# A change to a kernel

A Trainium2 kernel in Tile. Each change is traced through the code before it is run; then its result is given, and at the end why.

## The inputs

From the reference program:

~~~python
D_MODEL = 1024
BATCH = 1
SEQ = 256
DEPTH = 2
N_A = DEPTH // 2
N_B = DEPTH - N_A
N_HEADS = 8
HEAD_DIM = D_MODEL // (2 * N_HEADS)
V_DIM = 2 * HEAD_DIM
CONV_WIDTH = 3
N_GROUPS = 4
EXPERTS_PER_GROUP = 4
N_EXPERTS = N_GROUPS * EXPERTS_PER_GROUP
TOP_K = 2
D_EXPERT = D_MODEL // 2
Q_BLOCK = 128
EPS = 1e-6
NEG_INF = -1e30
kernel_name = "yoco_shortconv_diffattn_hmoe_adaln"
_drawn_inputs = setup_inputs
def setup_inputs(seed: int = 0) -> dict:
    key = jax.random.key(seed)
    ks = iter(jax.random.split(key, 40))
    D = D_MODEL
    f32 = jnp.float32
    def nrm(shape, s):
        return jax.random.normal(next(ks), shape, f32) * s
    return {
        "x": nrm((BATCH, SEQ, D), 1.0),
        "c": nrm((BATCH, D), 1.0),
        "mod_w": nrm((DEPTH, D, 6 * D), 0.5 * D ** -0.5),
        "mod_b": nrm((DEPTH, 6 * D), 0.02),
        "norm_mix_g": 1.0 + nrm((DEPTH, D), 0.02),
        "norm_ffn_g": 1.0 + nrm((DEPTH, D), 0.02),
        "conv_in_w": nrm((N_A, D, 3 * D), D ** -0.5),
        "conv_w": nrm((N_A, CONV_WIDTH, D), CONV_WIDTH ** -0.5),
        "conv_b": nrm((N_A, D), 0.02),
        "conv_out_w": nrm((N_A, D, D), D ** -0.5),
        "kv_mod_w": nrm((D, 2 * D), 0.5 * D ** -0.5),
        "kv_mod_b": nrm((2 * D,), 0.02),
        "kv_norm_g": 1.0 + nrm((D,), 0.02),
        "kv_w": nrm((D, 2 * D), D ** -0.5),
        "q_w": nrm((N_B, D, D), D ** -0.5),
        "lam_q1": nrm((N_B, HEAD_DIM), 0.1),
        "lam_k1": nrm((N_B, HEAD_DIM), 0.1),
        "lam_q2": nrm((N_B, HEAD_DIM), 0.1),
        "lam_k2": nrm((N_B, HEAD_DIM), 0.1),
        "subln_g": 1.0 + nrm((N_B, V_DIM), 0.02),
        "o_w": nrm((N_B, D, D), D ** -0.5),
        "router_group_w": nrm((DEPTH, D, N_GROUPS), D ** -0.5),
        "router_group_b": nrm((DEPTH, N_GROUPS), 0.01),
        "router_exp_w": nrm((DEPTH, D, N_EXPERTS), D ** -0.5),
        "router_exp_b": nrm((DEPTH, N_EXPERTS), 0.01),
        "exp_w1": nrm((DEPTH, N_EXPERTS, D, D_EXPERT), D ** -0.5),
        "exp_w3": nrm((DEPTH, N_EXPERTS, D, D_EXPERT), D ** -0.5),
        "exp_w2": nrm((DEPTH, N_EXPERTS, D_EXPERT, D), D_EXPERT ** -0.5),
        "final_norm_g": 1.0 + nrm((D,), 0.02),
    }
def setup_inputs(seed=0):
    import zlib
    import numpy as np
    out = dict(_drawn_inputs(seed))
    spreads = {}
    factors = {'norm_mix_g': 3.212,
     'norm_ffn_g': 3.769,
     'conv_b': 6.073,
     'kv_mod_b': 5.704,
     'kv_norm_g': 8.0,
     'lam_q1': 4.506,
     'lam_k1': 5.762,
     'lam_q2': 4.751,
     'lam_k2': 8.0,
     'subln_g': 7.807,
     'router_group_b': 6.49,
     'router_exp_b': 7.587,
     'final_norm_g': 2.743}
    for name, (base, spread) in spreads.items():
        noise = np.random.default_rng([zlib.crc32(name.encode()), seed]).standard_normal(out[name].shape)
        drawn = base * np.exp(spread * noise) if base else spread * noise
        out[name] = __import__('jax').numpy.asarray(drawn.astype(out[name].dtype))
    for name, factor in factors.items():
        out[name] = (out[name] * factor).astype(out[name].dtype)
    return out
~~~

## The kernel

This version passes the check below. Parts that the changes do not touch are left out, as marked.

~~~python
import math
from contextlib import ExitStack
import concourse.bass as bass
import concourse.tile as tile
from concourse import mybir
from concourse._compat import with_exitstack
from concourse.masks import make_identity
F32 = mybir.dt.float32
FR = mybir.dt.float32r
BF16 = mybir.dt.bfloat16
I32 = mybir.dt.int32
ALU = mybir.AluOpType
AF = mybir.ActivationFunctionType
AX = mybir.AxisListType
PSUM = bass.MemoryType.PSUM
D = 1024
S = 256
K = 8
NH = 8
NE = 16
CAP = 64
EPS = 1e-6
LAMBDA_INIT = 0.8 - 0.6 * math.exp(-0.3)
NW = 15
NT = 11
LA = 3
OV = 3, 6
@with_exitstack
def tile_yoco_trunk(ctx: ExitStack, tc: tile.TileContext,
                    x, c, mod_w, mod_b, norm_mix_g, norm_ffn_g, conv_in_w, conv_w, conv_b,
                    conv_out_w, kv_mod_w, kv_mod_b, kv_norm_g, kv_w, q_w, lam_q1, lam_k1,
                    lam_q2, lam_k2, subln_g, o_w, router_group_w, router_group_b,
                    router_exp_w, router_exp_b, exp_w1, exp_w3, exp_w2, final_norm_g, out):
    nc = tc.nc
    PE, V, A, G = nc.tensor, nc.vector, nc.scalar, nc.gpsimd
    const = ctx.enter_context(tc.tile_pool(name="const", bufs=1))
    wp = ctx.enter_context(tc.tile_pool(name="wp", bufs=NW))
    bigp = ctx.enter_context(tc.tile_pool(name="bigp", bufs=4))
    rowp = ctx.enter_context(tc.tile_pool(name="rowp", bufs=2))
    p2k = ctx.enter_context(tc.tile_pool(name="p2k", bufs=NT))
    p1 = ctx.enter_context(tc.tile_pool(name="p1", bufs=1))
    sm = ctx.enter_context(tc.tile_pool(name="sm", bufs=1))
    acc = ctx.enter_context(tc.tile_pool(name="acc", bufs=8, space=PSUM))
    ctx.enter_context(tc.manual_schedule())
    def ps(name):
        return acc.tile([128, 512], F32, name=name, tag="acc")
    def hi_part(hi, a):
        A.activation(hi, a, AF.Copy)
    def lo_part(eng, lo, a, hi):
        eng.tensor_tensor(lo, a, hi.bitcast(F32), op=ALU.subtract)
    def t2k(name, dt=F32, n=512):
        return p2k.tile([128, n], dt, name=name, tag="t2k")
    def pk(w):
        return w.rearrange("(p k) f -> p k f", p=128)
    def kp(w):
        return w.rearrange("(k p) f -> p k f", p=128)
    def half(h):
        return slice(512 * h, 512 * h + 512)
    stream = []
    def add(*ks, n=2):
        for i in range(n):
            for key, src in ks:
                m = src.shape[1] // n
                stream.append((key, i * m, src[:, i * m:i * m + m]))
    def mod_chunk(l, v, h):
        add((("mod", l, v, h), pk(mod_w[l][:, half(2 * v + h)])))
    def pair(l, n, last=False):
        es = (2 * n, 2 * n + 1)
        add(*((("w1", l, e), pk(exp_w1[l, e])) for e in es))
        add(*((("w3", l, e), pk(exp_w3[l, e])) for e in es), n=4 if last else 2)
        if last:
            for h in range(2):
                add(*((("w2", l, e, h), pk(exp_w2[l, e])[:, :, half(h)]) for e in es), n=2 + 2 * h)
        else:
            add(*((("w2", l, e), pk(exp_w2[l, e])) for e in es))
    for v in range(2):
        for h in range(2):
            mod_chunk(0, v, h)
    CIN = [(blk, j) for j in range(2) for blk in "cvb"]
# ... lines 80 to 91 left out
    for h in range(4):
        add((("kv", h), pk(kv_w[:, half(h)])))
        if h < 2:
            mod_chunk(1, 0, h)
            if h == 1:
                mod_chunk(1, 1, 0)
        else:
            mod_chunk(1, (1, 2)[h - 2], (1, 0)[h - 2])
    for h, vs in enumerate((((2, 1),), ((3, 0), (3, 1)))):
# ... lines 101 to 110 left out
    where, size, tiles = {}, {}, {}
    for i, (key, k0, src) in enumerate(stream):
        where[key, k0] = i
        size[key] = src.shape[1]
    nxt = [0]
    part = [None, 2048]
    def upto(n):
        while nxt[0] < min(n, len(stream)):
            key, k0, src = stream[nxt[0]]
            kn, fn = src.shape[1:]
            if kn * fn < 2048:
                if part[1] == 2048:
                    part[:] = [wp.tile([128, 2048], F32, name="w"), 0]
                w = part[0][:, part[1]:part[1] + kn * fn].rearrange("p (n f) -> p n f", n=kn)
                part[1] += kn * fn
            else:
                w = wp.tile([128, kn, fn], F32, name="w")
            nc.sync.dma_start(w, src)
            tiles[key, k0] = w
            nxt[0] += 1
    def W(key, k, n=1):
        k0 = k - k % size[key]
        upto(where[key, k0] + 1)
        w = tiles[key, k0]
        return w[:, k - k0, :] if n == 1 else w[:, k - k0:k - k0 + n, :]
    prepared, order = {}, []
    def prepare(n):
        while len(prepared) < min(n, len(order)):
            kk = order[len(prepared)]
            w = W(*kk)
            hi, lo = t2k("whi", FR), t2k("wlo", FR)
            hi_part(hi, w)
            lo_part(V if kk[1] % 4 == 1 and kk[0] not in (("q", 1), ("o", 0), ("o", 1)) else G, lo, w, hi)
            prepared[kk] = hi, lo
    def parts(key, k):
        prepare(order.index((key, k)) + LA)
        return prepared[key, k]
    class Proj:
        def __init__(self, key, xh, xl, across, name):
            self.key, self.xh, self.xl, self.across = key, xh, xl, across
            self.p = [ps(name), ps(name)]
            if across:
                for p in self.p:
                    PE.matmul(p, lhsT=zero.to_broadcast([128, 128]), rhs=zero.to_broadcast([128, 512]),
                              start=True, stop=False)
        def step(self, k, tts=(0, 1)):
            wh, wl = parts(self.key, k)
            xh, xl = self.xh(k), self.xl(k)
            for i, (w, x) in enumerate(((wh, xh), (wh, xl), (wl, xh))):
                first, last = k + i == 0, k + i == K + 1
                if self.across:
                    for b in range(4):
                        PE.matmul(self.p[b // 2][:, 256 * (b % 2):256 * (b % 2) + 256],
                                  lhsT=w[:, 128 * b:128 * b + 128], rhs=x,
                                  start=False, stop=last and b % 2 == 1)
                else:
                    for tt in tts:
                        PE.matmul(self.p[tt], lhsT=x[:, 128 * tt:128 * tt + 128], rhs=w,
                                  start=first, stop=last)
    xs = const.tile([128, 2, D], F32, name="xs")
    for tt in range(2):
        nc.sync.dma_start(xs[:, tt], x[0, 128 * tt:128 * tt + 128, :])
    R = const.tile([42, 512], F32, name="R")
# ... lines 174 to 185 left out
    ident = const.tile([128, 128], F32, name="ident")
    make_identity(nc, ident)
    neghalf = const.tile([128, 16], F32, name="neghalf")
    G.memset(neghalf, -0.5)
    sel4 = const.tile([128, 1], F32, name="sel4")
# ... lines 191 to 193 left out
    zero = const.tile([128, 1], BF16, name="zero")
    G.memset(zero, 0.0)
    ones = const.tile([128, 128], F32, name="ones")
    G.memset(ones, 1.0)
    iot = const.tile([128, 128], F32, name="iot")
    G.iota(iot, pattern=[[1, 128]], base=0, channel_multiplier=0,
           allow_small_or_imprecise_dtypes=True)
    tri = const.tile([128, 128], F32, name="tri")
# ... lines 202 to 204 left out
    low4 = const.tile([128, 4, 4], F32, name="low4")
# ... lines 206 to 208 left out
    tmp = wp.tile([128, 2048], F32, name="w")
# ... lines 210 to 217 left out
    rb = const.tile([128, 2, 20], F32, name="rb")
# ... lines 219 to 230 left out
    Rc = const.tile([128, K, 21], F32, name="Rc")
    V.tensor_copy(Rc, pcol[:, 0:21 * K].rearrange("p (k v) -> p k v", k=K))
    cact = const.tile([128, K], F32, name="cact")
    A.activation(cact, Rc[:, :, 20], AF.Silu)
    def gemv_pe(key):
        p = ps("pg")
        for i in range(2):
            for j in range(4):
                PE.matmul(p[32 * j:32 * j + 32], lhsT=cact[:, 4 * i + j:4 * i + j + 1].to_broadcast([128, 32]), rhs=W(key, 4 * i + j),
                          start=i == 0, stop=i == 1)
        g = t2k("gsb")
        A.activation(g, p, AF.Copy)
        return g, sel4
    def gemv_v(key):
        g = t2k("gsb")
        def op(k):
            if k == 0:
                V.tensor_scalar(g, W(key, 0), cact[:, 0:1], None, op0=ALU.mult)
            else:
                V.scalar_tensor_tensor(g, W(key, k), cact[:, k:k + 1], g, op0=ALU.mult, op1=ALU.add)
        def add_bias(r):
            V.scalar_tensor_tensor(g[0:42], R, ident[0:42, r:r + 1], g[0:42], op0=ALU.mult, op1=ALU.add)
        return g, ones[:, 0:1], op, add_bias
    waiting, running, ready = [], [], []
    def step(n):
        for _ in range(n):
# ... lines 257 to 271 left out
    def finish(age=0):
        while ready and ready[0][1] >= age:
            ready.pop(0)[0].finish()
    def tick(n):
        step(n)
        for t in ready:
            t[1] += 1
        finish(3)
    class Cols:
        def __init__(self, keys):
            self.keys, self.pc = list(keys), None
            self.part = []
        def next_key(self):
            return self.keys[len(self.part)]
        def finish(self):
            if self.pc is None:
                self.pc = sm.tile([128, K], F32, name="pcs", bufs=4)
                self.h = 0
            g, s = self.part[self.h]
            p = ps("pc")
            rng = slice(64 * self.h, 64 * self.h + 64)
            for k in range(K):
                PE.matmul(p[rng, k:k + 1], lhsT=g[:, k::8], rhs=s, start=True, stop=True)
            V.tensor_copy(self.pc[rng], p[rng, 0:K])
            self.h += 1
    class Row:
        def __init__(self, l, v):
            self.l, self.v = l, v
            self.row = rowp.tile([128, D], F32, name="row")
            self.part, self.h = [], 0
        def next_key(self):
            return "mod", self.l, self.v, len(self.part)
        def bias(self, h):
            return 12 * self.l + 2 * self.v + h
        def finish(self):
            g, s = self.part[self.h]
            p = ps("pr")
            if s is sel4:
                row_bias(p, self.bias(self.h), start=True, stop=False)
            PE.matmul(p, lhsT=s.to_broadcast([128, 128]), rhs=g, start=s is not sel4, stop=True)
            A.activation(self.row[:, half(self.h)], p, AF.Copy)
            self.h += 1
    def pe_start(task):
        task.part.append(gemv_pe(task.next_key()))
    def at_once(task):
        pe_start(task)
        task.finish()
    def mod_cols(l, v):
        return Cols([("mod", l, v, h) for h in range(2)])
    def shift_scale(prefix, csh, csc, v, gidx):
        sh = const.tile([128, K], F32, name=prefix + "sh")
        V.tensor_add(sh, csh.pc, Rc[:, :, v])
        gsc = const.tile([128, K], F32, name=prefix + "gs")
        V.scalar_tensor_tensor(gsc, csc.pc, 1.0, Rc[:, :, v + 1], op0=ALU.add, op1=ALU.add)
        V.tensor_mul(gsc, gsc, Rc[:, :, gidx])
        return sh, gsc
    def row_bias(p, r, **kw):
        PE.matmul(p, lhsT=ident[0:42, r:r + 1].to_broadcast([42, 128]), rhs=R, **kw)
    class Norm:
        def __init__(self):
            self.ss = sm.tile([128, 2, 2], F32, name="ss", bufs=2)
        def square(self, tt, h):
            A.activation(t2k("sq"), xs[:, tt, half(h)], AF.Square, accum_out=self.ss[:, tt, h:h + 1])
        def rstd(self):
            ms = sm.tile([128, 2], F32, name="ms", bufs=2)
            V.tensor_add(ms, self.ss[:, :, 0], self.ss[:, :, 1])
            V.tensor_scalar(ms, ms, 1.0 / D, EPS, op0=ALU.mult, op1=ALU.add)
            rstd = sm.tile([128, 2], F32, name="rstd", bufs=2)
            G.tensor_tensor(rstd, ms, neghalf[:, 0:2], op=ALU.pow)
            return rstd
        def apply(self):
            rstd = self.rstd()
            xn = bigp.tile([128, 2, D], F32, name="xn", tag="big")
            V.tensor_scalar(xn[:, 0], xs[:, 0], rstd[:, 0:1], None, op0=ALU.mult)
            A.activation(xn[:, 1], xs[:, 1], AF.Copy, scale=rstd[:, 1:2])
            return xn
    def transposed(xn, k2):
        p = ps("ph")
        for kk in range(2):
            for tt in range(2):
                PE.transpose(p[:, 256 * kk + 128 * tt:256 * kk + 128 * tt + 128],
                             xn[:, tt, 2 * k2 + kk::8], ident)
        return p
    def pairs(p):
        return p.rearrange("p (k t) -> p k t", k=2)
    def modulate(h, mod, k, on_v, src=None):
        sh, gsc = mod
        src = h if src is None else src
        if on_v:
            V.tensor_scalar(h, src, gsc[:, k:k + 1], sh[:, k:k + 1], op0=ALU.mult, op1=ALU.add)
        else:
            A.activation(h, src, AF.Identity, scale=gsc[:, k:k + 1], bias=sh[:, k:k + 1])
    def split(xh, xl, x, eng):
        hi_part(xh, x)
        lo_part(eng, xl, x, xh)
    def route(l, hT, fill):
        lp = ps("lp")
        for i in range(2):
            for j in range(4):
                PE.matmul(lp[32 * j:32 * j + 32, 0:S], lhsT=rw[:, l, 4 * i + j, :],
                          rhs=hT[:, 4 * i + j, :], start=i == 0, stop=i == 1)
        lq = p2k.tile([128, S], F32, name="lq", tag="t2k")
        V.tensor_copy(lq, lp[:, 0:S])
        lt = ps("lt")
        for tt in range(2):
            PE.transpose(lt[:, 128 * tt:128 * tt + 128], lq[:, 128 * tt:128 * tt + 128], ident)
        fill()
        lg = sm.tile([128, 2, 20], F32, name="lg")
        V.tensor_reduce(lg, lt[:, 0:S].rearrange("p (t j n) -> p t n j", t=2, j=4)[:, :, 0:20],
                        axis=AX.X, op=ALU.add)
        V.tensor_add(lg, lg, rb[:, None, l, :].to_broadcast([128, 2, 20]))
        r4 = lg.rearrange("p t (g e) -> p (t g) e", e=4)
        b4 = [128, 10, 4, 4]
        mine, other = r4[:, :, :, None].to_broadcast(b4), r4[:, :, None, :].to_broadcast(b4)
        ahead = p1.tile(b4, F32, name="ahead", tag="ohc", bufs=4)
        tie = p1.tile(b4, F32, name="tie", tag="ohc", bufs=4)
        V.tensor_tensor(ahead, other, mine, op=ALU.is_gt)
        V.tensor_tensor(tie, other, mine, op=ALU.is_equal)
        V.tensor_mul(tie, tie, low4[:, None, :, :].to_broadcast(b4))
        V.tensor_add(ahead, ahead, tie)
        rank = sm.tile([128, 2, 20], F32, name="rank")
        V.tensor_reduce(rank.rearrange("p t (g e) -> p (t g) e", e=4), ahead, axis=AX.X, op=ALU.add)
        ohg = sm.tile([128, 2, 4], F32, name="ohg")
        V.tensor_scalar(ohg, rank[:, :, 0:4], 1.0, None, op0=ALU.is_lt)
        sel = sm.tile([128, 3, NE], F32, name="sel")
        for t in range(2):
            V.scalar_tensor_tensor(sel[:, t].rearrange("p (g e) -> p g e", g=4),
                                   rank[:, t, 4:20].rearrange("p (g e) -> p g e", g=4), 2.0,
                                   ohg[:, t, :, None].to_broadcast([128, 4, 4]),
                                   op0=ALU.is_lt, op1=ALU.mult)
        pp = ps("pp")
        PE.matmul(pp[:, 0:32], lhsT=tri, rhs=sel[:, 0:2].rearrange("p t e -> p (t e)"),
                  start=True, stop=False)
        PE.matmul(pp[:, 16:32], lhsT=ones, rhs=sel[:, 0], start=False, stop=True)
        fill()
        m5 = sm.tile([128, 10, 1], F32, name="m5")
        V.tensor_reduce(m5, r4, axis=AX.X, op=ALU.max)
        ex = sm.tile([128, 2, 20], F32, name="ex")
        e4 = ex.rearrange("p t (g e) -> p (t g) e", e=4)
        V.tensor_sub(e4, r4, m5.to_broadcast([128, 10, 4]))
        A.activation(ex, ex, AF.Exp)
        if l == 0:
            A.activation(lsum, lsum, AF.Exp)
        posm = sm.tile([128, 2, NE], F32, name="posm")
        V.scalar_tensor_tensor(posm.rearrange("p t e -> p (t e)"), pp[:, 0:32], 1.0,
                               sel[:, 0:2].rearrange("p t e -> p (t e)"), op0=ALU.add, op1=ALU.mult)
        V.tensor_scalar(posm, posm, -1.0, None, op0=ALU.add)
        G.tensor_tensor(sel[:, 2], sel[:, 0], sel[:, 1], op=ALU.add)
        def weights():
            V.scalar_tensor_tensor(ex[:, :, 4:20], rank[:, :, 4:20], 2.0, ex[:, :, 4:20],
                                   op0=ALU.is_lt, op1=ALU.mult)
            den = sm.tile([128, 2, 5], F32, name="den")
            V.tensor_reduce(den.rearrange("p t g -> p (t g)"), e4, axis=AX.X, op=ALU.add)
            V.reciprocal(den, den)
            V.tensor_mul(ohg, ohg, den[:, :, 1:5])
            V.tensor_mul(ohg, ohg, den[:, :, 0:1].to_broadcast([128, 2, 4]))
            comb = sm.tile([128, 2, NE], F32, name="comb")
            c4 = [128, 2, 4, 4]
            V.tensor_mul(comb.rearrange("p t (g e) -> p t g e", g=4),
                         ex[:, :, 4:20].rearrange("p t (g e) -> p t g e", g=4),
                         ohg[:, :, :, None].to_broadcast(c4))
            return comb
        return posm, weights, sel[:, 2]
    def most(tot):
        pp = ps("pp")
        PE.matmul(pp[:, 0:16], lhsT=ones, rhs=tot, start=True, stop=True)
        cnt = sm.tile([128, 1], F32, name="cnt")
        V.tensor_reduce(cnt, pp[:, 0:16], axis=AX.X, op=ALU.max)
        cnti = sm.tile([128, 1], I32, name="cnti")
        V.tensor_copy(cnti, cnt)
        return cnti
    class Gather:
        def __init__(self, m, xhl, posm, comb, mod):
            self.m, self.xhl, self.comb, self.mod = m, xhl, comb, mod
            self.oh = p1.tile([128, 2, 4, CAP], FR, name="ohe")
            for tt in range(2):
                V.tensor_tensor(self.oh[:, tt], iot[:, None, 0:CAP].to_broadcast([128, 4, CAP]),
                                posm[:, tt, 4 * m:4 * m + 4][:, :, None].to_broadcast([128, 4, CAP]),
                                op=ALU.is_equal)
            self.xg = bigp.tile([128, K, 4 * CAP], F32, name="xg", tag="big")
        def part(self, k4):
            for k2 in range(2 * k4, 2 * k4 + 2):
                p = ps("pgx")
                for kk in range(2):
                    k, i = 2 * k2 + kk, 0
                    for tt in range(2):
                        for x in self.xhl:
                            PE.matmul(p[:, 256 * kk:256 * kk + 256], lhsT=x[:, tt, k::8],
                                      rhs=self.oh[:, tt].rearrange("p e s -> p (e s)"),
                                      start=i == 0, stop=i == 3)
                            i += 1
                for kk in range(2):
                    k = 2 * k2 + kk
                    modulate(self.xg[:, k], self.mod, k, kk == 0, p[:, 256 * kk:256 * kk + 256])
        def back(self):
            oh = self.oh.bitcast(F32)
            self.st = p2k.tile([128, 2, S], FR, name="sct", tag="t2k")
            self.cs = sm.tile([128, 2], F32, name="cs", bufs=2)
            p, pc = ps("psc"), ps("pcs")
            for i in range(2):
                o = [oh[:, tt, 2 * i:2 * i + 2].rearrange("p e s -> p (e s)") for tt in range(2)]
                for tt in range(2):
                    PE.transpose(p[:, 256 * i + 128 * tt:256 * i + 128 * tt + 128], o[tt], ident)
                e = 4 * self.m + 2 * i
                for tt in range(2):
                    PE.matmul(pc[:, 2 * i:2 * i + 2], lhsT=o[tt], rhs=self.comb[0][:, tt, e:e + 2],
                              start=tt == 0, stop=tt == 1)
            A.activation(self.st, p.rearrange("p (i t) -> p i t", i=2), AF.Copy)
            for i in range(2):
                r = slice(64 * i, 64 * i + 64)
                A.activation(self.cs[r], pc[r, i:4:2], AF.Copy)
    def moe_up(l, n, xg, nm, mid=None):
        es = (2 * n, 2 * n + 1)
        p = ps("p" + nm)
        for k in range(K):
            for i in range(2):
                c = 64 * (2 * (n % 2) + i)
                PE.matmul(p[64 * i:64 * i + 64], lhsT=xg[:, k, c:c + 64],
                          rhs=W((nm, l, es[i]), k), start=k == 0, stop=k == K - 1)
            if k == 3 and mid is not None:
                mid()
        return p
    def moe_hid(pw1, pw3):
        s = t2k("silu")
        A.activation(s, pw1, AF.Silu)
        V.tensor_mul(s, s, pw3)
        return s
    def moe_hid_T(hid):
        p = ps("pht")
        for k in range(4):
            PE.transpose(p[:, 128 * k:128 * k + 128], hid[:, k::4], ident)
        hT = p2k.tile([128, 4, 128], F32, name="hidT", tag="t2k")
        A.activation(hT, p.rearrange("p (k s) -> p k s", k=4), AF.Copy)
        return hT
    def moe_down(l, n, hT, cs, row, st):
        es = (2 * n, 2 * n + 1)
        ys = []
        py = [ps("py") for _ in range(2)]
        last = l == 1 and n == 7
        for h, k in [(h, k) for h in range(2) for k in range(4)]:
            for i in range(2):
                w = W(("w2", l, es[i], h), k) if last else W(("w2", l, es[i]), k)[:, half(h)]
                PE.matmul(py[h][64 * i:64 * i + 64], lhsT=hT[:, k, 64 * i:64 * i + 64],
                          rhs=w, start=k == 0, stop=k == 3)
            if last and (h, k) == (1, 1):
                moe_scatter(ys, st, then1, (0,))
            if k == 3:
                y = t2k("y")
                V.scalar_tensor_tensor(y, py[h], cs[:, n % 2:n % 2 + 1], row[:, half(h)],
                                       op0=ALU.mult, op1=ALU.mult)
                if n == 7:
                    ys.append((y,))
                else:
                    ys.append((t2k("yh", FR), t2k("yl", FR)))
                    split(*ys[h], y, G)
        return ys, st
    def moe_scatter(ys, st, then=None, hs=(0, 1)):
        for h in hs:
            for tt in range(2):
                p = ps("psx")
                sel = st[:, 128 * tt:128 * tt + 128]
                if len(ys[h]) == 1:
                    PE.matmul(p, lhsT=sel.bitcast(F32), rhs=ys[h][0], start=True, stop=True)
                else:
                    for i, v in enumerate(ys[h]):
                        PE.matmul(p, lhsT=sel, rhs=v, start=i == 0, stop=i == 1)
                V.tensor_add(xs[:, tt, half(h)], xs[:, tt, half(h)], p)
                if then is not None:
                    then(tt, h)
    def moe_overflow(l, xhl, posm, comb, cnti, sh, gsc, row):
        v = nc.values_load(cnti[0:1, 0:1], min_val=0, max_val=S)
        with tc.If(v > CAP):
            with tc.For_i(0, NE, 1) as ei:
                pc = sm.tile([128, 2, 1], F32, name="ovp")
                cc = sm.tile([128, 2, 1], F32, name="ovc")
                V.tensor_copy(pc, posm[:, :, bass.ds(ei, 1)])
                V.tensor_copy(cc, comb[:, :, bass.ds(ei, 1)])
                pb = sm.tile([128, 2, 1], F32, name="ovb")
                oh = p1.tile([128, 2, 128], FR, name="ovo", tag="ohe")
                sc = p1.tile([128, 2, 128], F32, name="ovs", tag="ohc", bufs=4)
                xg = wp.tile([128, K, 128], F32, name="w")
                st = p2k.tile([128, S], F32, name="ovst", tag="t2k")
                wt = wp.tile([128, 2 * D], F32, name="w")
                wt2 = wp.tile([128, D], F32, name="w")
                shd = p2k.tile([128, 2, 128], F32, name="ovsl", tag="t2k")
                s, hd = shd[:, 0], shd[:, 1]
                y = t2k("ovy0"), t2k("ovy1")
                for b in range(2):
                    lo = CAP + 128 * b
                    V.tensor_scalar(pb, pc, float(-lo), None, op0=ALU.add)
                    for tt in range(2):
                        V.tensor_scalar(oh[:, tt], iot[:, 0:128], pb[:, tt], None, op0=ALU.is_equal)
                        V.tensor_scalar(sc[:, tt], oh[:, tt].bitcast(F32), cc[:, tt], None, op0=ALU.mult)
                    for k4 in range(2):
                        p = ps("ovg")
                        for kk in range(4):
                            for i, a in enumerate(xhl):
                                for tt in range(2):
                                    PE.matmul(p[:, 128 * kk:128 * kk + 128],
                                              lhsT=a[:, tt, 4 * k4 + kk::8], rhs=oh[:, tt],
                                              start=i + tt == 0, stop=i + tt == 2)
                        for kk in range(4):
                            k = 4 * k4 + kk
                            V.tensor_scalar(xg[:, k], p[:, 128 * kk:128 * kk + 128],
                                            gsc[:, k:k + 1], sh[:, k:k + 1],
                                            op0=ALU.mult, op1=ALU.add)
                    p = ps("ovt")
                    for tt in range(2):
                        PE.transpose(p[:, 128 * tt:128 * tt + 128], sc[:, tt], ident)
                    V.tensor_copy(st, p[:, 0:S])
                    py = [ps("ovy"), ps("ovy")]
                    for fb in range(4):
                        fs = slice(128 * fb, 128 * fb + 128)
                        w1 = wt[:, 0:D].rearrange("p (k f) -> p k f", k=K)
                        w3 = wt[:, D:2 * D].rearrange("p (k f) -> p k f", k=K)
                        w2 = wt2
                        nc.sync.dma_start(w1, exp_w1[l, bass.ds(ei, 1), :, fs].rearrange(
                            "e (p k) f -> p (e k) f", p=128))
                        nc.sync.dma_start(w3, exp_w3[l, bass.ds(ei, 1), :, fs].rearrange(
                            "e (p k) f -> p (e k) f", p=128))
                        nc.sync.dma_start(w2, exp_w2[l, bass.ds(ei, 1), fs, :].rearrange(
                            "e p f -> p (e f)"))
                        p = ps("ovh")
                        for j, w in enumerate((w1, w3)):
                            for k in range(K):
                                PE.matmul(p[:, 128 * j:128 * j + 128], lhsT=w[:, k, :],
                                          rhs=xg[:, k, :], start=k == 0, stop=k == K - 1)
                        A.activation(s, p[:, 0:128], AF.Silu)
                        V.tensor_mul(hd, s, p[:, 128:256])
                        for h in range(2):
                            PE.matmul(py[h], lhsT=hd, rhs=w2[:, half(h)],
                                      start=fb == 0, stop=fb == 3)
                    for h in range(2):
                        V.tensor_mul(y[h], py[h], row[:, half(h)])
                    for h in range(2):
                        for tt in range(2):
                            p = ps("ovsx")
                            PE.matmul(p, lhsT=st[:, 128 * tt:128 * tt + 128], rhs=y[h],
                                      start=True, stop=True)
                            V.tensor_add(xs[:, tt, half(h)], xs[:, tt, half(h)], p)
    def moe(l, norm, sh, gsc, row, fill, then):
        xn = norm.apply()
        fill()
        hT = bigp.tile([128, K, S], F32, name="hT", tag="big")
        for k2 in range(K // 2):
            p = transposed(xn, k2)
            for kk in range(2):
                modulate(hT[:, 2 * k2 + kk], (sh, gsc), 2 * k2 + kk, kk == 0, p[:, 256 * kk:256 * kk + 256])
        xhl = [bigp.tile([128, 2, D], FR, name=n, tag="big") for n in ("xh", "xl")]
        for h in range(2):
            split(*(v[:, :, half(h)] for v in xhl), xn[:, :, half(h)], G)
        posm, comb, tot = route(l, hT, fill)
        comb = [comb]
        gs = {}
        def gather(n, stage):
            if n > 6:
                return
            if stage == 0:
                gs[n] = gs[n + 1] = Gather(n // 2, xhl, posm, comb, (sh, gsc))
            gs[n].part(stage)
        def rest():
            gather(0, 1)
            comb[0] = comb[0]()
        gather(0, 0)
        late = None
        for n in range(8):
            last = l == 1 and n == 7
            if last:
                upto(len(stream))
            g = gs[n]
            pw1 = moe_up(l, n, g.xg, "w1", rest if n == 0 else None)
            if n in (5, 6):
                fill()
            if last and late is not None:
                moe_scatter(*late)
            pw3 = moe_up(l, n, g.xg, "w3")
            hid = moe_hid(pw1, pw3)
            if late is not None and not last:
                moe_scatter(*late)
            if n == 0:
                fill()
                g.back()
            hT = moe_hid_T(hid)
            gather(n - n % 2 + 2, n % 2)
            late = moe_down(l, n, hT, g.cs, row, g.st[:, n % 2])
            if n % 2 and n < 7:
                gs[n + 1].back()
            if n == max(0, OV[l] - 2):
                cnti = most(tot)
            if l == 0 and n == 7:
                prepare(len(prepared) + 3)
            if n == OV[l]:
                moe_scatter(*late)
                late = None
                upto(len(stream) if l else where[("w1", l, 2 * n + 2), 0] + NW - 3)
                moe_overflow(l, xhl, posm, comb[0], cnti, sh, gsc, row)
        moe_scatter(*late, then, (1,) if l == 1 else (0, 1))
    norm = Norm()
    for tt in range(2):
        for h in range(2):
            norm.square(tt, h)
    xn = norm.apply()
    hT = bigp.tile([128, K, S], F32, name="hT", tag="big")
    for k2 in range(K // 2):
        A.activation(hT[:, 2 * k2:2 * k2 + 2], pairs(transposed(xn, k2)), AF.Copy)
    csh, csc = mod_cols(0, 0), mod_cols(0, 1)
    for t in (csh, csc):
        for _ in range(2):
            at_once(t)
    order.extend((("cin", *c), k) for c in CIN for k in range(K))
    order.extend((("cout", h), k) for h in range(2) for k in range(K))
    prepare(2)
    amod = shift_scale("a0", csh, csc, 0, 14)
    hTh, hTl = (bigp.tile([128, K, S], FR, name=n, tag="big") for n in ("hTh", "hTl"))
    for k in range(0, K + 2, 2):
        if k < K:
            for kk in (k, k + 1):
                modulate(hT[:, kk], amod, kk, True)
            hi_part(hTh[:, k:k + 2], hT[:, k:k + 2])
        if k > 0:
            lo_part(V, hTl[:, k - 2:k], hT[:, k - 2:k], hTh[:, k - 2:k])
    rw = const.tile([128, 2, K, 32], F32, name="rw")
    G.memset(rw, 0.0)
# ... lines 695 to 697 left out
    lsum = const.tile([128, 2], F32, name="lsum")
    V.tensor_mul(lamv[:, 0:4:2], lamv[:, 0:4:2], lamv[:, 1:4:2])
    V.tensor_reduce(lsum, lamv[:, 0:4:2], axis=AX.X, op=ALU.add)
    pcv = ps("pcv")
    PE.transpose(pcv[:, 0:33], C33, ident[0:33, 0:33])
    cw = const.tile([128, 33], F32, name="cw")
# ... lines 704 to 706 left out
    waiting.extend(t for t in (rowa, csh, csc) for _ in range(2))
    yT = bigp.tile([128, K, S], F32, name="yT", tag="big")
    yTh, yTl = hTh, hTl
    for i, (blk, j) in enumerate(CIN):
        if blk == "c":
            czs = bigp.tile([128, 2, 4, S], F32, name="czs", tag="big")
            cs, zs = czs[:, 0], czs[:, 1]
        pr = Proj(("cin", blk, j), lambda k: hTh[:, k], lambda k: hTl[:, k], True, "pci")
        for k in range(K):
# ... lines 716 to 719 left out
        for b2 in range(2):
            pv = pr.p[b2].rearrange("p (b t) -> p b t", b=2)
            bs = slice(2 * b2, 2 * b2 + 2)
            if blk == "c":
                A.activation(cs[:, bs], pv, AF.Copy)
            elif blk == "v":
                V.tensor_mul(zs[:, bs], pv, cs[:, bs])
                for b in (2 * b2, 2 * b2 + 1):
                    ch = 4 * j + b
                    zc = cs[:, b]
                    V.tensor_scalar(zc, zs[:, b], cw[:, 16 + ch:17 + ch],
                                    cw[:, 24 + ch:25 + ch], op0=ALU.mult, op1=ALU.add)
                    for d in (1, 2):
                        t = 2 - d
                        V.scalar_tensor_tensor(zc[:, d:S], zs[:, b, 0:S - d], cw[:, 8 * t + ch:8 * t + ch + 1],
                                               zc[:, d:S], op0=ALU.mult, op1=ALU.add)
            else:
                V.tensor_mul(yT[:, 4 * j + 2 * b2:4 * j + 2 * b2 + 2], pv, cs[:, bs])
    for k in (4, 6):
        split(yTh[:, k:k + 2], yTl[:, k:k + 2], yT[:, k:k + 2], V)
    def residual(p, row, norm, tt, h):
        t = t2k("t")
        V.tensor_mul(t, p, row.row[:, half(h)])
        (V if h else G).tensor_tensor(xs[:, tt, half(h)], xs[:, tt, half(h)], t, op=ALU.add)
        norm.square(tt, h)
    step(100)
    finish()
    sh, gsc = shift_scale("f0", csh, csc, 3, 16)
    rowf = Row(0, 5)
    waiting.append(rowf)
# ... lines 750 to 755 left out
        for tt in range(2):
# ... lines 757 to 763 left out
    def fill0():
        if fl:
            fl.pop(0)()
# ... lines 767 to 770 left out
    order.extend((("o", h), k) for h in range(2) for k in range(6, 8))
    moe(0, norm, sh, gsc, rowf.row, fill0, normB.square)
    xn = normB.apply()
    hh, hl = (bigp.tile([128, K, S], FR, name=n, tag="big") for n in ("hh", "hl"))
    qh = wp.tile([128, K, S], F32, name="w")
    ph = [transposed(xn, k2) for k2 in range(K // 2)]
    kvh = []
    for k2 in range(K // 2 + 1):
        if k2 < K // 2:
            kvh.append(pairs(t2k("kvh")))
            for kk in range(2):
                modulate(kvh[k2][:, kk], kvmod, 2 * k2 + kk, True, ph[k2][:, 256 * kk:256 * kk + 256])
            hi_part(hh[:, 2 * k2:2 * k2 + 2], kvh[k2])
        if k2 > 0:
            ks = slice(2 * k2 - 2, 2 * k2)
            lo_part(V, hl[:, ks], kvh[k2 - 1], hh[:, ks])
    kT = bigp.tile([128, NH, S], F32, name="kT", tag="big")
    vv = bigp.tile([128, 2, D], F32, name="vv", tag="big")
    scratch = wp.tile([128, 2048], F32, name="w")
# ... lines 790 to 799 left out
    waiting.extend(t for t in (csh, csc, rowa, fsh) for _ in range(2))
    for j in range(4):
        pr = Proj(("kv", j), lambda k: hh[:, k], lambda k: hl[:, k], j < 2, "pkv")
        for k in range(K):
            pr.step(k)
            tick(1 + k % 2 if j < 3 else 1)
            if j == 0 and k < K // 2:
                A.activation(qh[:, 2 * k:2 * k + 2], pairs(ph[k]), AF.Copy)
            if (j, k) == (3, 0):
                while len(csc.part) < 2:
                    step(1)
                finish()
                qmod = shift_scale("a1", csh, csc, 6, 15)
                for kk in range(K):
                    modulate(qh[:, kk], qmod, kk, kk % 3 != 2)
            if j == 3:
# ... lines 816 to 827 left out
    nlam = sm.tile([128, 1], F32, name="nlam")
    V.scalar_tensor_tensor(nlam, lsum[:, 1:2], -LAMBDA_INIT, lsum[:, 0:1], op0=ALU.add, op1=ALU.subtract)
    subc = sm.tile([128, 1], F32, name="subc")
    V.tensor_scalar(subc, cw[:, 32:33], 1.0 - LAMBDA_INIT, None, op0=ALU.mult)
    qT = wp.tile([128, NH, S], F32, name="w")
# ... lines 833 to 835 left out
    def q_chunk(j):
        return Proj(("q", j), lambda k: hh[:, k], lambda k: hl[:, k], True, "pq")
    def q_done(j, pr):
        for u in range(2):
            h = 4 * j + 2 * u
            A.activation(qT[:, h:h + 2], pr.p[u].rearrange("p (b t) -> p b t", b=2), AF.Copy)
    biases = {}
    def head_bias(h):
        biases[h] = p1.tile([128, S], F32, name="bias", tag="ohc", bufs=4)
        G.tensor_scalar(biases[h], dist, 2.0 ** (-8.0 * (h + 1) / NH), None, op0=ALU.mult)
    def scores(h):
        scs[h] = ps("psc0"), ps("psc1")
        for qb in (1, 0):
            for i, p in enumerate(scs[h]):
                PE.matmul(p[:, cols[qb]], lhsT=qT[64 * i:64 * i + 64, h, 128 * qb:128 * qb + 128],
                          rhs=kT[64 * i:64 * i + 64, h, 0:128 * (qb + 1)], start=True, stop=True)
    def biased(h):
        pr = prb[:, h % 2]
        st = sts[h] = sm.tile([128, 4, 4], F32, name="sms", bufs=4)
        for qb in (1, 0):
            for i, p in enumerate(scs[h]):
                V.tensor_tensor_reduce(pr[:, i, cols[qb]], p[:, cols[qb]], biases[h][:, S - 128 * (qb + 1):S],
                                       scale=0.125, scalar=-3.0e38, op0=ALU.add, op1=ALU.max,
                                       accum_out=st[:, 0, 2 * qb + i:2 * qb + i + 1])
        V.tensor_scalar(st[:, 1], st[:, 0], -1.0, None, op0=ALU.mult)
    def exps(h):
        pr, st = prb[:, h % 2], sts[h]
        for qb in (1, 0):
            for i in range(2):
                c = 2 * qb + i
                A.activation(pr[:, i, cols[qb]], pr[:, i, cols[qb]], AF.Exp, bias=st[:, 1, c:c + 1],
                             accum_out=st[:, 2, c:c + 1])
    def combine(h):
        pr, st = prb[:, h % 2], sts[h]
        V.reciprocal(st[:, 3], st[:, 2])
        V.scalar_tensor_tensor(st[:, 1, 0:2], st[:, 3, 1:4:2], nlam, st[:, 2, 0:4:2], op0=ALU.mult, op1=ALU.mult)
        for qb in (1, 0):
            V.scalar_tensor_tensor(pr[:, 0, cols[qb]], pr[:, 1, cols[qb]], st[:, 1, qb:qb + 1],
                                   pr[:, 0, cols[qb]], op0=ALU.mult, op1=ALU.add)
    def probs_T(h):
        p = ps("paT")
        for b in range(3):
            PE.transpose(p[:, 128 * b:128 * b + 128], prb[:, h % 2, 0, 128 * b:128 * b + 128], ident)
        aT = p2k.tile([128, 3, 128], F32, name="aT", tag="t2k")
        A.activation(aT, p[:, 0:384].rearrange("p (b q) -> p b q", b=3), AF.Copy)
        aTs[h] = aT
    def attend(h):
        aT = aTs[h]
        po = pos[h] = ps("poo")
        hs = slice(128 * h, 128 * h + 128)
        PE.matmul(po[:, 0:128], lhsT=aT[:, 2], rhs=vv[:, 0, hs], start=True, stop=True)
        PE.matmul(po[:, 128:256], lhsT=aT[:, 0], rhs=vv[:, 0, hs], start=True, stop=False)
        PE.matmul(po[:, 128:256], lhsT=aT[:, 1], rhs=vv[:, 1, hs], start=False, stop=True)
        o = ons[h] = p1.tile([128, 2, 128], F32, name="on", tag="ohc", bufs=4)
        for t in range(2):
            A.activation(o[:, t], po[:, 128 * t:128 * t + 128], AF.Square,
                         scale=sts[h][:, 3, 2 * t:2 * t + 1], accum_out=sts[h][:, 0, t:t + 1])
    def head_rstd(h):
        st = sts[h]
        V.tensor_scalar(st[:, 0, 0:2], st[:, 0, 0:2], 1.0 / 128, EPS, op0=ALU.mult, op1=ALU.add)
        G.tensor_tensor(st[:, 1, 2:4], st[:, 0, 0:2], neghalf[:, 0:2], op=ALU.pow)
        G.tensor_tensor(st[:, 0, 2:4], st[:, 1, 2:4], st[:, 3, 0:4:2], op=ALU.mult)
    def head_norm(h):
        for t in range(2):
            A.activation(ons[h][:, t], pos[h][:, 128 * t:128 * t + 128], AF.Copy,
                         scale=sts[h][:, 0, 2 + t:3 + t])
    def head_T(h):
        p = ps("pot")
        for t in range(2):
            PE.transpose(p[:, 128 * t:128 * t + 128], ons[h][:, t], ident)
        V.tensor_scalar(oT[:, h], p[:, 0:S], subc, None, op0=ALU.mult)
    def head_hi(h):
        hi_part(oTh[:, h], oT[:, h])
    def head_lo(h):
        lo_part(V, oTl[:, h], oT[:, h], oTh[:, h])
    def when(f, h):
        if 0 <= h < NH:
            f(h)
# ... lines 914 to 956 left out
    sh, gsc = shift_scale("f1", fsh, fsc, 9, 17)
    for h in range(2):
        for tt in range(2):
# ... lines 960 to 963 left out
    frow = rowp.tile([128, D], F32, name="row")
    def final_row(h):
        p = ps("pf")
        row_bias(p, 38 + h, start=True, stop=True)
        A.activation(frow[:, half(h)], p, AF.Copy)
    fl1 = [lambda: (pe_start(rowf), pe_start(rowf)), rowf.finish, lambda: None, rowf.finish,
           lambda: final_row(0), lambda: final_row(1)]
    def fill1():
        if fl1:
            fl1.pop(0)()
    ss = sm.tile([128, 2, 2], F32, name="ss", bufs=2)
    ms = sm.tile([128, 2], F32, name="ms", bufs=2)
    def then1(tt, h):
# ... lines 977 to 982 left out
        rstd = sm.tile([128, 2], F32, name="rstd", bufs=2)
# ... lines 984 to 988 left out
        o = bigp.tile([128, 2, D], F32, name="xo", tag="big")
# ... lines 990 to 996 left out
_INS = ['x', 'c', 'mod_w', 'mod_b', 'norm_mix_g', 'norm_ffn_g', 'conv_in_w', 'conv_w', 'conv_b',
# ... lines 998 to 1000 left out
_OUTS = [((1, 256, 1024), 'float32')]
def kernel(**inputs):
# ... lines 1003 to 1009 left out
    for name in _INS:
        a = _np.ascontiguousarray(inputs[name])
        arrays[f"in_{name}_dram"] = a
        args.append(nc.dram_tensor(f"in_{name}_dram", a.shape, _mybir.dt.from_np(a.dtype),
                                   kind="ExternalInput").ap())
    for i, (shape, dtype) in enumerate(_OUTS):
        args.append(nc.dram_tensor(f"out_{i}_dram", shape, _mybir.dt.from_np(_np.dtype(dtype)),
# ... lines 1017 to 1022 left out
~~~

## The check

Each version is built for the chip and then run in the instruction-level simulator with its race detector on. The run must end, and the outputs must be finite and agree with the reference within bounds. A version can fail by a data race, a semaphore race, a deadlock, NaN or inf, wrong values, a read of memory that it has not written, or a refusal by the build. The simulator fills memory that was never written with NaN and refuses most reads of bytes that still belong to an earlier tile. Tile gives a tile its slot at its first write; tiles of one tag take their slots in the order in which the code first writes them, while other ready work may be reordered; a deadlock over slots is found when the kernel is built. The race detector takes semaphore waits and drains, with what follows from them, as order. Queue order serves between TensorE's matmuls and transposes, except in the row-tile case below; on another engine it does not order a compute instruction's write after an earlier compute instruction's read, whatever the distance. It also counts as data races, when nothing orders them, two engines on one PSUM bank and 32-partition quadrant, reads included; two matmuls from different row tiles of one tiling mode into one bank and quadrant; and two Pool instructions in which different Q7 cores both read or both write the same 16 partitions, the cores being counted from each operand's start partition. A wait on an engine's compute instruction covers its earlier compute instructions. Most reads of SBUF or PSUM bytes last written under another tensor's name are refused, padding included.

## Change 1, to the kernel above

~~~diff
--- before.py
+++ after.py
@@ -21,7 +21,7 @@
 CAP = 64
 EPS = 1e-6
 LAMBDA_INIT = 0.8 - 0.6 * math.exp(-0.3)
-NW = 15
+NW = 14
 NT = 11
 LA = 3
 OV = 3, 6
@@ -35,7 +35,7 @@
     PE, V, A, G = nc.tensor, nc.vector, nc.scalar, nc.gpsimd
     const = ctx.enter_context(tc.tile_pool(name="const", bufs=1))
     wp = ctx.enter_context(tc.tile_pool(name="wp", bufs=NW))
-    bigp = ctx.enter_context(tc.tile_pool(name="bigp", bufs=4))
+    bigp = ctx.enter_context(tc.tile_pool(name="bigp", bufs=5))
     rowp = ctx.enter_context(tc.tile_pool(name="rowp", bufs=2))
     p2k = ctx.enter_context(tc.tile_pool(name="p2k", bufs=NT))
     p1 = ctx.enter_context(tc.tile_pool(name="p1", bufs=1))
@@ -443,43 +443,40 @@
     class Gather:
         def __init__(self, m, xhl, posm, comb, mod):
             self.m, self.xhl, self.comb, self.mod = m, xhl, comb, mod
-            self.oh = p1.tile([128, 2, 4, CAP], FR, name="ohe")
+            self.oh = p1.tile([128, 2, 8, CAP], FR, name="ohe")
             for tt in range(2):
-                V.tensor_tensor(self.oh[:, tt], iot[:, None, 0:CAP].to_broadcast([128, 4, CAP]),
-                                posm[:, tt, 4 * m:4 * m + 4][:, :, None].to_broadcast([128, 4, CAP]),
+                V.tensor_tensor(self.oh[:, tt], iot[:, None, 0:CAP].to_broadcast([128, 8, CAP]),
+                                posm[:, tt, 8 * m:8 * m + 8][:, :, None].to_broadcast([128, 8, CAP]),
                                 op=ALU.is_equal)
-            self.xg = bigp.tile([128, K, 4 * CAP], F32, name="xg", tag="big")
-        def part(self, k4):
-            for k2 in range(2 * k4, 2 * k4 + 2):
-                p = ps("pgx")
-                for kk in range(2):
-                    k, i = 2 * k2 + kk, 0
-                    for tt in range(2):
-                        for x in self.xhl:
-                            PE.matmul(p[:, 256 * kk:256 * kk + 256], lhsT=x[:, tt, k::8],
-                                      rhs=self.oh[:, tt].rearrange("p e s -> p (e s)"),
-                                      start=i == 0, stop=i == 3)
-                            i += 1
-                for kk in range(2):
-                    k = 2 * k2 + kk
-                    modulate(self.xg[:, k], self.mod, k, kk == 0, p[:, 256 * kk:256 * kk + 256])
-        def back(self):
+            self.xg = [bigp.tile([128, K, 4 * CAP], F32, name="xg", tag="big") for _ in range(2)]
+        def part(self, k0, n):
+            for k in range(k0, k0 + n):
+                p, i = ps("pgx"), 0
+                for tt in range(2):
+                    for x in self.xhl:
+                        PE.matmul(p, lhsT=x[:, tt, k::8], rhs=self.oh[:, tt].rearrange("p e s -> p (e s)"),
+                                  start=i == 0, stop=i == 3)
+                        i += 1
+                for q in range(2):
+                    modulate(self.xg[q][:, k], self.mod, k, q == 0, p[:, 256 * q:256 * q + 256])
+        def back(self, q):
             oh = self.oh.bitcast(F32)
-            self.st = p2k.tile([128, 2, S], FR, name="sct", tag="t2k")
-            self.cs = sm.tile([128, 2], F32, name="cs", bufs=2)
+            st = p2k.tile([128, 2, S], FR, name="sct", tag="t2k")
+            cs = sm.tile([128, 2], F32, name="cs", bufs=2)
             p, pc = ps("psc"), ps("pcs")
             for i in range(2):
-                o = [oh[:, tt, 2 * i:2 * i + 2].rearrange("p e s -> p (e s)") for tt in range(2)]
+                o = [oh[:, tt, 4 * q + 2 * i:4 * q + 2 * i + 2].rearrange("p e s -> p (e s)") for tt in range(2)]
                 for tt in range(2):
                     PE.transpose(p[:, 256 * i + 128 * tt:256 * i + 128 * tt + 128], o[tt], ident)
-                e = 4 * self.m + 2 * i
+                e = 8 * self.m + 4 * q + 2 * i
                 for tt in range(2):
                     PE.matmul(pc[:, 2 * i:2 * i + 2], lhsT=o[tt], rhs=self.comb[0][:, tt, e:e + 2],
                               start=tt == 0, stop=tt == 1)
-            A.activation(self.st, p.rearrange("p (i t) -> p i t", i=2), AF.Copy)
+            A.activation(st, p.rearrange("p (i t) -> p i t", i=2), AF.Copy)
             for i in range(2):
                 r = slice(64 * i, 64 * i + 64)
-                A.activation(self.cs[r], pc[r, i:4:2], AF.Copy)
+                A.activation(cs[r], pc[r, i:4:2], AF.Copy)
+            return st, cs
     def moe_up(l, n, xg, nm, mid=None):
         es = (2 * n, 2 * n + 1)
         p = ps("p" + nm)
@@ -547,7 +544,7 @@
                 V.tensor_copy(pc, posm[:, :, bass.ds(ei, 1)])
                 V.tensor_copy(cc, comb[:, :, bass.ds(ei, 1)])
                 pb = sm.tile([128, 2, 1], F32, name="ovb")
-                oh = p1.tile([128, 2, 128], FR, name="ovo", tag="ohe")
+                oh = p1.tile([128, 2, 128], FR, name="ovo", tag="ohc", bufs=4)
                 sc = p1.tile([128, 2, 128], F32, name="ovs", tag="ohc", bufs=4)
                 xg = wp.tile([128, K, 128], F32, name="w")
                 st = p2k.tile([128, S], F32, name="ovst", tag="t2k")
@@ -623,39 +620,38 @@
         posm, comb, tot = route(l, hT, fill)
         comb = [comb]
         gs = {}
-        def gather(n, stage):
-            if n > 6:
-                return
-            if stage == 0:
-                gs[n] = gs[n + 1] = Gather(n // 2, xhl, posm, comb, (sh, gsc))
-            gs[n].part(stage)
+        def gather(m, k0, n):
+            if k0 == 0:
+                gs[m] = Gather(m, xhl, posm, comb, (sh, gsc))
+            gs[m].part(k0, n)
         def rest():
-            gather(0, 1)
+            gather(0, 4, 4)
             comb[0] = comb[0]()
-        gather(0, 0)
+        gather(0, 0, 4)
         late = None
         for n in range(8):
             last = l == 1 and n == 7
             if last:
                 upto(len(stream))
-            g = gs[n]
-            pw1 = moe_up(l, n, g.xg, "w1", rest if n == 0 else None)
+            g, q = gs[n // 4], n // 2 % 2
+            pw1 = moe_up(l, n, g.xg[q], "w1", rest if n == 0 else None)
             if n in (5, 6):
                 fill()
             if last and late is not None:
                 moe_scatter(*late)
-            pw3 = moe_up(l, n, g.xg, "w3")
+            pw3 = moe_up(l, n, g.xg[q], "w3")
             hid = moe_hid(pw1, pw3)
             if late is not None and not last:
                 moe_scatter(*late)
             if n == 0:
                 fill()
-                g.back()
+                st, cs = g.back(0)
             hT = moe_hid_T(hid)
-            gather(n - n % 2 + 2, n % 2)
-            late = moe_down(l, n, hT, g.cs, row, g.st[:, n % 2])
+            if n in (2, 3):
+                gather(1, 4 * (n - 2), 4)
+            late = moe_down(l, n, hT, cs, row, st[:, n % 2])
             if n % 2 and n < 7:
-                gs[n + 1].back()
+                st, cs = gs[(n + 1) // 4].back((n + 1) // 2 % 2)
             if n == max(0, OV[l] - 2):
                 cnti = most(tot)
             if l == 0 and n == 7:
~~~

### Trace

1. The diff in order.
 - `NW` 15 → 14: pool `wp`, and the look-ahead `+ NW - 3`.
 - `bigp` 4 → 5 slots, tag "big".
 - `Gather`: `oh` goes to [128,2,8,64], `xg` becomes a list of two "big" tiles, one bank now holds one k for eight experts, and `back(q)` returns `st, cs`.
 - Overflow: `ovo` moves from tag "ohe" to "ohc".
 - `moe`: two Gathers instead of four, with new indices for `gs`, `q`, `back`.

2. Space. A `wp` slot is 2048·4 = 8192 B and a "big" slot is 2·1024·4 = 8192 B, so those two cancel. "ohe" grows from 2·4·64·4 = 2048 B to 4096 B. "ohc" stays at 1024 B per slot, since `ovo` is 2·128·4 = 1024 B. Growth is 2048 B.
 - Pools: wp 114688, bigp 40960, rowp 8192, p2k 22528, p1 4096 + 4096. Sum 194560.
 - Printed const tiles, rounded to 32 B: xs 8192, R 2048, ident/ones/iot/tri 2048, rw 2048, Rc 672, rb 160, cw 160, neghalf and low4 128, sel4/zero/cact/lsum 128, five shift/scale pairs 320. Sum 15904.
 - Printed sm tiles: about 1952.
 - Total 212416 B against about 212,800 B (about 208 KiB by the Trainium skill's page on SBUF). The printed tiles fit by about 400 B. The homes of `lamv`, `C33` and `dist` are in lines left out, so a small chance of a space refusal stays open.

3. Gather operands. `posm[:, tt, 8*m:8*m+8]` gives 0:8 and 8:16 for m = 0, 1, inside 16. The matmul rhs is 8·64 = 512 columns, and the output of 512 fp32 is 2048 B, one bank. The four matmuls (tt 0,1 by xh,xl) start at i = 0 and stop at i = 3, one group per bank. `modulate` reads columns 0:256 on V and 256:512 on A from the same bank. Could these collide? Tile's bank tracking puts an order between two engines on one bank of one tensor, so the pair is serialized.

4. Expert indices. Slot q of m covers experts 8m+4q..8m+4q+3.
 - n=0: gs[0], q=0, columns 0 and 64. n=2: gs[0], q=1, experts 4,5, columns 0 and 64 of xg[1]. n=7: gs[1], q=1, experts 14,15, `c` = 128 and 192, matching local experts 6,7 of `oh`.
 - `back`: n=0 → back(0); end of n=1 → gs[0].back(1); n=3 → gs[1].back(0); n=5 → gs[1].back(1). In back(1) of m=1, `e` = 12, 14, right for the combine weights.
 Values agree throughout.

5. `oh` lifetime, one slot. Gather 1 writes it in iteration n=2. The last readers of Gather 0's `oh` are its back(1) at the end of n=1 and its parts in n=0. All come earlier in program order, so the slot is released. During the overflow of l=0 at n=3, Gather 1's `oh` is still needed by back(1) at n=5. Would `ovo` wait for it? `ovo` now uses "ohc", with four slots, where `ahead` and `tie` are dead. No wait on "ohe" arises.

6. "big" lifetime, five slots. At the start of gathering, xh and xl are live, xn ends with the split and hT with route, so g0a and g0b find room. At n=2, g0a was last read by the w3 matmuls of n=1. Then live are xh, xl, g0b, g1a, g1b = 5, exactly the pool. xh and xl stay live until the overflow at n=3 or n=6, and nothing allocates "big" before that. Later, xn, hh, hl, kT, vv are five at most. No cycle here.

7. `wp` at the overflow of l=0, n=3. `upto(where[w1 of pair 4] + NW - 3)` now loads 11 tiles from that base. The overflow takes `xg`, `wt`, `wt2`, three more: 11 + 3 = 14, equal to `NW`. The formula follows the constant, so this one closes.

8. `wp` at the overflow of l=1, n=6. The other arm is `upto(len(stream) if l`, which has no `NW` in it. Which tiles of pair 7 does it load? `pair(l, n, last=True)`:
 - w1: two experts, n=2, chunks [128,4,512] = 2048 elements, not below 2048, so 4 full tiles.
 - w3: n=4, chunks [128,2,512] = 1024, eight of them packed two per tile: 4 tiles.
 - w2 h=0: n=2, chunks [128,2,512] = 1024, four of them: 2 tiles.
 - w2 h=1: n=4, chunks [128,1,512] = 512, eight of them packed four per tile: 2 tiles.
 Sum 12. No leftover of `part` shifts this: each group fills its tiles to 2048. The stream layout lines 101 to 110 are partly left out, but `last = l == 1 and n == 7` and the `("w2", l, es[i], h)` keys in `moe_down` show pair 7 uses this form.

9. Who releases them? Each of the 12 is read only by `moe_up`/`moe_down` with n = 7, emitted after `moe_overflow`. The overflow body first writes `wt` and `wt2` by DMA and `xg` by V, each its own `wp` slot, and all three are live together across the b and fb loops. Demand is 12 + 3 = 15. The old `NW` of 15 met this exactly; the new one is 14.

10. Could reordering save it? The three tiles are inside `tc.If` / `tc.For_i`, which Tile schedules as a unit without interleaving outside instructions, and the n = 7 matmuls come after that unit. Tiles of one tag are also first written in code order, so the twelve loads precede the three. Pair 6's weights are all consumed before, so only two slots are free. The third tile waits for a release that only instructions behind the block can give. The branch not being taken at run time does not help, since slots are assigned at the build.

11. Forecast. Indices, banks, "big", "ohe" and "ohc" hold. The space sum is tight but fits on the printed lines. The certain fault, on every schedule, is the wait over slots in `wp` at the layer-1 overflow, found when the kernel is built: a deadlock.

Verdict before the run: it deadlocks (chance of passing: 4 in 100).

### Result

The version deadlocked.

~~~text
DeadlockException: Deadlock detected!
Tile w_6029 (needed by I-6009, BassTileConditionalBlock from kernel.py::540) is waiting for a slot of tag 'w' (without tag= or offset=, a tile's tag is its name) of pool 'wp' (bufs=14); only 12 of that tag's slots are held (by w_5959, w_5961, w_5963, w_5965, w_5967, w_5970, w_5973, w_5976, w_5979, w_5982, w_5985, w_5990), but this control-flow block can't start until as many are free as its body uses.
If the tiles on a line above must be live at the same time, raise bufs= for their tag or give some of them another tag.
  line 1014, in kernel: with _tile.TileContext(nc) as tc:
~~~

## Trying a fix

Steps 8 to 10 found this: the 12 held slots of `wp` are pair 7's, and the block's three tiles exceed `bufs=14`. The layer-1 prefetch must stop at 11 tiles; the last tile holds four w2 pieces, hence `len(stream) - 4`. This keeps `NW = 14` for the fifth "big" slot.

~~~diff
--- before.py
+++ after.py
@@ -660,5 +660,5 @@
                 moe_scatter(*late)
                 late = None
-                upto(len(stream) if l else where[("w1", l, 2 * n + 2), 0] + NW - 3)
+                upto(len(stream) - 4 if l else where[("w1", l, 2 * n + 2), 0] + NW - 3)
                 moe_overflow(l, xhl, posm, comb[0], cnti, sh, gsc, row)
         moe_scatter(*late, then, (1,) if l == 1 else (0, 1))
~~~

Eleven held tiles and the block's three make 14. The four withheld pieces exactly fill one tile, loaded by `upto(len(stream))` at n = 7 once the block has released its slots. The layer-0 bound is already 11. The main remaining risk is SBUF space: the printed tiles leave only about 400 B for tiles on left-out lines. A smaller one is the "big" slots of `xo`, for which the dead `xh`, `xl` and older `xg` should leave room. Chance of passing: 86 in 100.

The patched version passed the check.

The run confirms the cure: 11 held and 3 wanted fit 14, and the space and `xo` risks did not materialise; it was not run on a chip. It adds no order beyond what the slots require. What it gives up is loading the last w2 tile before the overflow block. The literal `- 4` still does not follow `NW`, so that bound needs mending again if `NW` falls further.

## Why change 1 failed

The deciding rule is the message's: this conditional block cannot start until as many slots of tag `w` are free as its body uses. The holders are read only in iteration n = 7, behind that block, and slots are assigned at the build, so the branch outcome at run time plays no part. Before the change, `NW = 15` met the demand exactly and protected the unbounded prefetch.

On a chip. The build stops while the instructions are being ordered, so no program exists and nothing reaches a chip.

The trace in hindsight. The forecast was right, by the real cause. Steps 8 and 9 decided it. Step 10 has one false detail: "The third tile waits for a release". By the message, the whole block cannot start until as many slots are free as its body uses, so none of its three tiles gets a slot first.

The sums of step 2 recount to 212416 B. Its open space doubt rested on left-out lines; the patched version has the same pools and passes, which settles it. Step 8 rested partly on left-out stream lines, and the twelve named holders bear it out. The trace named no second fault.

To carry over. When a pool's `bufs` is lowered, or more of its tiles are held across a `tc.If` block or used in its body, recount the tiles held across that block plus the tiles its body uses. Look first at any prefetch bound that does not follow the constant, such as `len(stream)` here.
